# A change to a kernel

A Trainium2 kernel in raw Bass. Each change is traced through the code before it is run; then its result is given, and at the end why.

## The inputs

From the reference program:

~~~python
D_MODEL = 1024
BATCH = 1
SEQ = 256
DEPTH = 2
MEM_LEN = 256
CONV_DIM = 512
CONV_WIDTH = 3
MLA_HEADS = 8
QK_NOPE_DIM = 64
QK_ROPE_DIM = 32
V_HEAD_DIM = 64
Q_RANK = 384
KV_RANK = 256
ROPE_BASE = 10000.0
Q_BLOCK = 128
XATTN_HEADS = 4
XATTN_HEAD_DIM = D_MODEL // XATTN_HEADS
N_EXPERTS = 64
TOP_K = 8
N_GROUPS = 8
TOPK_GROUPS = 4
EXPERT_DIM = 256
SHARED_DIM = 256
ROUTE_SCALE = 2.5
LN_EPS = 1e-5
RMS_EPS = 1e-6
DEEPNORM_ALPHA = (2 * DEPTH) ** 0.25
DEEPNORM_BETA = (8 * DEPTH) ** -0.25
IN_SPLIT_SIZES = (CONV_DIM, CONV_DIM, CONV_DIM, Q_RANK, KV_RANK, QK_ROPE_DIM, D_MODEL, D_MODEL)
IN_DIM = 3 * CONV_DIM + Q_RANK + KV_RANK + QK_ROPE_DIM + 2 * D_MODEL
kernel_name = 'hybrid_conv_mla_memxattn_moe_deepnorm'
~~~

The reference program's inputs, by name, type and shape:

~~~text
x: float32 [1, 256, 1024]
mem: float32 [1, 256, 1024]
positions: int32 [1, 256]
w_in: float32 [2, 1024, 4256]
w_conv: float32 [2, 3, 1, 512]
w_conv_out: float32 [2, 512, 1024]
q_norm: float32 [2, 384]
w_uq: float32 [2, 384, 768]
kv_norm: float32 [2, 256]
w_uk: float32 [2, 256, 512]
w_uv: float32 [2, 256, 512]
w_attn_out: float32 [2, 512, 1024]
w_mix_out: float32 [2, 1024, 1024]
ln1_g: float32 [2, 1024]
ln1_b: float32 [2, 1024]
w_xq: float32 [2, 1024, 1024]
w_xk: float32 [2, 1024, 1024]
w_xv: float32 [2, 1024, 1024]
w_xo: float32 [2, 1024, 1024]
ln2_g: float32 [2, 1024]
ln2_b: float32 [2, 1024]
w_router: float32 [2, 1024, 64]
router_bias: float32 [2, 64]
w_gate: float32 [2, 64, 1024, 256]
w_up: float32 [2, 64, 1024, 256]
w_down: float32 [2, 64, 256, 1024]
ws_gate: float32 [2, 1024, 256]
ws_up: float32 [2, 1024, 256]
ws_down: float32 [2, 256, 1024]
ln3_g: float32 [2, 1024]
ln3_b: float32 [2, 1024]
~~~

## The kernel

This version passes the check below. Parts that the changes do not touch are left out, as marked.

~~~python
from contextlib import ExitStack
import numpy as np
import concourse.bass as bass
from concourse import mybir
ALU = mybir.AluOpType
ACT = mybir.ActivationFunctionType
AX_X = mybir.AxisListType.X
F32 = mybir.dt.float32
F32R = mybir.dt.float32r
I32 = mybir.dt.int32
P = 128
D_MODEL = 1024
SEQ = 256
DEPTH = 2
# ... lines 15 to 30 left out
GROUPS = 8
# ... lines 32 to 39 left out
TT = SEQ // P
KC = D_MODEL // P
BANK = 512
SLOT = KC * BANK
RING = 6
UNITS = 8
# ... lines 46 to 51 left out
SLOTS = 32
PAIRS = EXPERTS // 2
BATCH = 4
BODY_PAIRS = 2 * BATCH
BODIES = PAIRS // BODY_PAIRS
FIRST_BANKS = (0, 1, 2)
GATE_BANK, UP_BANK = 3, 0
RING_USES = 3 * BODY_PAIRS // UNITS
PADDED = EXPERTS + 2 * BATCH
# ... lines 61 to 82 left out
def job(stage, i=0):
# ... lines 84 to 99 left out
def build_trunk(nc, x, mem, positions, w_in, w_conv, w_conv_out, q_norm, w_uq, kv_norm, w_uk, w_uv,
                w_attn_out, w_mix_out, ln1_g, ln1_b, w_xq, w_xk, w_xv, w_xo, ln2_g, ln2_b,
                w_router, router_bias, w_gate, w_up, w_down, ws_gate, ws_up, ws_down, ln3_g, ln3_b, out):
    with ExitStack() as ctx:
        def sb(name, shape, dt=F32):
            return ctx.enter_context(nc.sbuf_tensor(name, shape, dt))
        def sem(name):
            return ctx.enter_context(nc.semaphore(name))
# ... lines 108 to 112 left out
        slot_gate = sb("slot_gate", [P, 2, BATCH])
# ... lines 114 to 117 left out
        earlier = tables[:, (DEPTH + 1) * N_PAR:]
        ident_r = sb("ident_r", [P, P], F32R)
        iota = sb("iota", [P, SLOTS])
# ... lines 121 to 141 left out
        stats = sb("stats", [P, TT, 12])
# ... lines 143 to 150 left out
        out_hi = sb("out_hi", [P, D_MODEL], F32R)
        sel = sb("sel", [P, BATCH, 2, TT, SLOTS], F32R)
        sel_gate = sb("sel_gate", [P, BATCH, 2, TT, SLOTS])
        out_lo = sb("out_lo", [P, D_MODEL], F32R)
        selT = sb("selT", [P, 2, BATCH, P], F32R)
# ... lines 156 to 182 left out
        S = view(6 * K, HEADS, 3 * P)
# ... lines 184 to 219 left out
        xg = view(2 * K, KC, BATCH, P)
# ... lines 221 to 229 left out
        gated = hidden[:, :].rearrange("p (k t) -> p k t", k=BATCH)
# ... lines 231 to 235 left out
        moe_sum = [ctx.enter_context(nc.psum_tensor(f"moe_sum{b}", [P, BANK], F32)) for b in range(4)]
# ... lines 237 to 254 left out
        filled = [sem(f"filled{b}") for b in range(WORK)]
        taken = [sem(f"taken{b}") for b in range(WORK)]
        act_order = sem("act_order")
        dve_order = sem("dve_order")
        pool_order = sem("pool_order")
        x_hi_ready = sem("x_hi_ready")
        x_split_ready = sem("x_split_ready")
        lead_loaded = sem("lead_loaded")
        next_half_loaded = sem("next_half_loaded")
        early_down_loaded = sem("early_down_loaded")
        last_up_loaded = sem("last_up_loaded")
        last_rows_loaded = sem("last_rows_loaded")
        shared_gate_read = sem("shared_gate_read")
        seeded = sem("seeded")
        squares_ready = sem("squares_ready")
        qk_ready = sem("qk_ready")
        conv_ready = sem("conv_ready")
        max_ready = sem("max_ready")
        exp_ready = sem("exp_ready")
        probs_ready = sem("probs_ready")
        y_ready = sem("y_ready")
        rstd_ready = sem("rstd_ready")
        moments_ready = sem("moments_ready")
        ln_rstd_ready = sem("ln_rstd_ready")
        ln_shift_ready = sem("ln_shift_ready")
        norm_ready = [sem("norm_ready_0"), sem("norm_ready_1")]
        ln_loaded = sem("ln_loaded")
        ln_applied = sem("ln_applied")
        first_applied = sem("first_applied")
        layer_done = sem("layer_done")
        xmax_ready = sem("xmax_ready")
        xprobs_ready = sem("xprobs_ready")
        chosen_ready = sem("chosen_ready")
        routing_ready = sem("routing_ready")
        shared_down = sem("shared_down")
        sel_ready = sem("sel_ready")
        sel_gate_ready = sem("sel_gate_ready")
        gate_up_done = sem("gate_up_done")
        silu_ready = sem("silu_ready")
        hid_ready = sem("hid_ready")
        gated_filled = sem("gated_filled")
        gated_ready = sem("gated_ready")
        selT_ready = sem("selT_ready")
        slot_gate_ready = sem("slot_gate_ready")
        hidT_filled = sem("hidT_filled")
        hidT_ready = sem("hidT_ready")
        gather_filled = [sem("gather_filled_a"), sem("gather_filled_b")]
        gather_ready = [sem("gather_ready_a"), sem("gather_ready_b")]
        down_filled = [sem("down_filled_0"), sem("down_filled_1")]
        hi_ready = [sem("hi_ready_0"), sem("hi_ready_1")]
        lo_ready = [sem("lo_ready_0"), sem("lo_ready_1")]
        straight_done = sem("straight_done")
        scattered = sem("scattered")
        out_stored = sem("out_stored")
        def alone(eng, s, value):
            eng.wait_ge(s, value)
            eng.sem_inc(passed, 1)
        def ordered(eng, s):
            n, last = [0], [None]
            def step(ins):
                n[0] += 1
                last[0] = (s, n[0])
                return ins.then_inc(s, 1)
            def tell(ins, semaphore, value):
                last[0] = (semaphore, value)
                return ins.then_inc(semaphore, 1)
            def take(ins, l, stage, i=0):
                b, k = job(stage, i)
                return tell(ins, taken[b], l * BANK_USES[b] + k)
            def settle():
                if last[0]:
                    eng.wait_ge(*last[0])
            def restart():
                if n[0]:
                    eng.wait_ge(s, n[0])
                    eng.sem_clear(s)
                n[0], last[0] = 0, None
            return step, tell, take, settle, restart
        def wait_filled(eng, l, stage, i=0):
            b, n = job(stage, i)
            eng.wait_ge(filled[b], l * BANK_USES[b] + n)
            return work[b]
        def wait_taken(eng, l, stage, count=None, first=0):
            last = {}
            for i in range(first, JOBS[stage] if count is None else first + count):
                b, n = job(stage, i)
                last[b] = n
            for b, n in last.items():
                eng.wait_ge(taken[b], l * BANK_USES[b] + n)
        def gathers_on(j):
            return j is not None and j < LONG_BODIES - 1
        def in_pieces(q, j):
            return j is None and q == BODY_PAIRS - 1
        def in_ring(l, n):
            return n % LONG if n < LONG_ENDS[l] else (n - LONG_ENDS[l]) % UNITS
        def order_of(l, j, m):
            n = j * 3 * BODY_PAIRS + m
            return n + AHEAD_UNITS if l < DEPTH - 1 and j >= AHEAD_AT else n
        def ahead_order(i):
            return AHEAD_AT * 3 * BODY_PAIRS + i
        def uses_of(l, n):
            return sum(in_ring(l, i) == in_ring(l, n) for i in range(n + 1))
        def place_of(l, m, j):
            if j is None:
                return m % UNITS, m // UNITS + 1
            n = order_of(l, j, m)
# ... lines 361 to 366 left out
        def snap(eng, value):
            return value if isinstance(value, int) else eng.snap(value)
        def chunks(slot, k, n, at=0):
# ... lines 370 to 376 left out
        def _(sp):
# ... lines 378 to 456 left out
            def wait_unit_read(m, pairs, halves):
                q, part = divmod(m - UNITS, 3)
                if part == 2:
                    alone(sp, down_filled[1], snap(sp, pairs + (q + 1)))
                else:
                    alone(sp, gate_up_done, snap(sp, halves + (2 * q + part + 1)))
            def wait_place_read(l, n, base):
# ... lines 464 to 470 left out
                q, part = divmod(last, 3)
                if part == 2:
                    alone(sp, down_filled[1], snap(sp, (base + 1) * BODY_PAIRS + (q + 1)))
                else:
                    alone(sp, gate_up_done, snap(sp, (base + 1) * (2 * BODY_PAIRS) + (2 * q + part + 1)))
            more, start = sp.alloc_register("sp_rounds"), sp.alloc_register("sp_start")
            base = 0
            for l in range(DEPTH):
                for n, name in enumerate(LOADS):
                    s = n % RING
                    if n < RING:
                        wait_unit_read(UNITS * RING_USES + s, base * BODY_PAIRS, base * (2 * BODY_PAIRS))
# ... lines 483 to 489 left out
                    for i, (dst, src) in enumerate(sources(name, l, s)):
# ... lines 491 to 510 left out
                def load_unit(m, pair_first, j=None, experts=range(2)):
                    u, (q, part) = place_of(l, m, j)[0], divmod(m, 3)
                    if in_pieces(q, j) and part == 1:
                        load_up_in_turn(u, pair_first)
                        return
                    if in_pieces(q, j) and part == 2:
                        load_rows_in_turn(u, pair_first)
                        return
                    for i in experts:
                        dst = unit[u][:, i * SLOT // 2:(i + 1) * SLOT // 2]
                        src = (e_gate, e_up, e_down)[part][bass.ds(pair_first + i, 1)].rearrange("o p k n -> (o p) (k n)")
# ... lines 522 to 536 left out
                first = [l * EXPERTS + 2 * q for q in range(BODY_PAIRS)]
# ... lines 538 to 569 left out
                def load_body(body, pair_firsts):
                    pairs, halves = snap(sp, (body + 1) * BODY_PAIRS), snap(sp, (body + 1) * (2 * BODY_PAIRS))
# ... lines 572 to 574 left out
                def load_ahead(i, w):
# ... lines 576 to 579 left out
                    for half in range(2):
                        ks = slice(half * KC // 2, (half + 1) * KC // 2)
                        sp.dma_start(dst[:, ks], src[:, ks]).then_inc(slot_loaded[in_ring(l, n)], 16)
                def firsts(i):
                    return [l * EXPERTS + i * (2 * BODY_PAIRS) + 2 * q for q in range(BODY_PAIRS)]
# ... lines 585 to 603 left out
                alone(sp, down_filled[1], snap(sp, (base + LONG_BODIES + 1) * BODY_PAIRS))
# ... lines 605 to 609 left out
            for half in range(2):
                cols = slice(half * BANK, (half + 1) * BANK)
# ... lines 612 to 615 left out
        def _(pool):
# ... lines 617 to 621 left out
            step(pool.iota(iota[:, :], pattern=[[1, SLOTS]], base=0, channel_multiplier=0,
# ... lines 623 to 632 left out
            for j, w in enumerate((ln1_g, ln1_b, ln2_g, ln2_b, ln3_g, ln3_b)):
# ... lines 634 to 638 left out
            def inverse_root(dst, src, ready):
                pool.tensor_tensor(dst, src, minus_half[:, :], ALU.pow).then_inc(ready, 1)
# ... lines 641 to 686 left out
        def _(pe):
# ... lines 688 to 710 left out
            def accumulate(dst, pairs, arrived=None):
                for k, (a, b) in enumerate(pairs):
# ... lines 713 to 731 left out
            pe.sem_inc(gate_up_done, 2 * BODY_PAIRS)
            pe.sem_inc(down_filled[1], BODY_PAIRS)
# ... lines 734 to 737 left out
            def write_whole(bank):
                for k in range(BANK // P):
                    pe.matmul(moe_sum[bank][:, k * P:(k + 1) * P], ident_r[:, :], ident_r[:, :],
                              start=(k == 0), stop=(k == BANK // P - 1), skip_group_check=True)
# ... lines 742 to 778 left out
            def by_feature(l, stage, i, src, weights, at=0, arrived=None, count=2):
                w = open_job(l, stage, i)
                k = weights.shape[1]
                for m in range(count):
                    cols = slice(at + m * P, at + (m + 1) * P)
# ... lines 784 to 791 left out
            done = 0
            for l in range(DEPTH):
                base = done
# ... lines 795 to 806 left out
                for i in range(2):
                    own_keys(l, "xk0", s, i, first_weights if l == 0 and i == 0 else None)
                    if l == 0 and i == 0:
                        pe.wait_ge(small_loaded, SMALL_LOADS * 16)
                        pe.transpose(moe_sum[0][:, 0:N_ROWS], par_rows[0:N_ROWS, :], ident[0:N_ROWS, 0:N_ROWS]
# ... lines 812 to 827 left out
                for i, blocks in enumerate(([(cqn, 0), (cqn, 1)], [(cqn, 2)], [(ckvn, 0), (ckvn, 1)])):
                    w = open_job(l, "rankT", i)
                    for j, (src, c) in enumerate(blocks):
# ... lines 831 to 881 left out
                for i in range(2):
# ... lines 883 to 885 left out
                    for pair in range(2):
                        for half in range(2):
                            h = 4 * i + 2 * pair + half
                            dst = w[half * V_DIM:(half + 1) * V_DIM, pair * SEQ:(pair + 1) * SEQ]
                            vh = slice(h * V_DIM, (h + 1) * V_DIM)
# ... lines 891 to 972 left out
                def share(t, w, part):
                    weights = chunks(slot, KC, EXPERT_DIM, (part // 2) * SLOT // 2)
                    cols = slice((part % 2) * P, (part % 2 + 1) * P)
                    return accumulate(w[:, part * P:(part + 1) * P],
# ... lines 977 to 986 left out
                for part in range(3):
                    mm = share(1, w, part)
                    if part == 1:
# ... lines 990 to 997 left out
                def add_shared(t, half, c):
# ... lines 999 to 1001 left out
                    return pe.matmul(moe_sum[2 * t + half][:, :], shared_cols(c, t),
                                     w_down_sb[:, c, half * BANK:(half + 1) * BANK],
                                     start=False, stop=False, skip_group_check=True)
# ... lines 1005 to 1012 left out
                def gather(c, bank):
                    dst = work[bank][:, :].rearrange("p (k t s) -> p k t s", t=TT, s=SLOTS)
                    for t in range(TT):
                        src = sel[:, :, :, t, :].rearrange("p k e s -> p (k e) s")
                        for part in (x_hi, x_lo):
                            mm = pe.matmul(dst[:, :, t, :], part[:, t, c * P:(c + 1) * P], src,
                                           start=(part is x_hi), stop=(part is x_lo))
                    mm.then_inc(gather_filled[c % 2], 1)
                def transpose_gated(bank):
                    for k in range(BATCH):
# ... lines 1023 to 1045 left out
                def scatter(b, k, order):
                    for part in (out_hi, out_lo):
                        for q, half in order:
                            rows = slice(q * SLOTS, (q + 1) * SLOTS)
                            mm = pe.matmul(moe_sum[2 * (q % TT) + half][:, :], selT[rows, b, k, :],
                                           part[rows, half * BANK:(half + 1) * BANK],
                                           start=False, stop=False, skip_group_check=True)
                    return mm
                def scatter_straight(b, k, pairs):
                    for half in range(2):
                        pe.wait_ge(hi_ready[half], pairs)
                        pe.wait_ge(lo_ready[half], pairs)
                    scatter(b, k, ((0, 0), (1, 0), (2, 1), (3, 1))).then_inc(straight_done, 1)
                def scatter_crossed(b, k, pairs):
                    pe.wait_ge(straight_done, pairs)
                    scatter(b, k, ((2, 0), (3, 0), (0, 1), (1, 1))).then_inc(scattered, 1)
                def expert_body(body, j=None):
                    loaded = [snap(pe, units_used(u, l, base, body, j) * 32) for u in (0, RING, UNITS)]
                    pairs = snap(pe, body * BODY_PAIRS)
                    batch = snap(pe, body * 2)
                    selections = snap(pe, body * 2 + l)
                    if j is None:
# ... lines 1068 to 1070 left out
                        def finish_last():
                            scatter_straight(1, BATCH - 1, pairs)
                            scatter_crossed(1, BATCH - 1, pairs)
                        gather_first(batch, finish_last)
                    for q in range(BODY_PAIRS):
                        b, k = q // BATCH, q % BATCH
# ... lines 1077 to 1091 left out
                        for part in range(2):
                            if part == 1 and head:
                                pe.wait_ge(gather_ready[0], chunks_taken)
                            if part == 1 and k == 3 and early:
                                pe.wait_ge(gated_ready, batch + (b + 2))
                            if part == 1 and l < DEPTH - 1 and j == AHEAD_AT and q == 0:
                                pe.wait_ge(memory_taken, 2 * AHEAD_UNITS)
                            arrived = wait_unit(3 * q + part).rearrange("p (e k n) -> p e k n", e=2, k=KC)
                            cols = slice(part * EXPERT_DIM, (part + 1) * EXPERT_DIM)
                            for c in range(KC):
                                if part == 1 and in_pieces(q, j) and c == KC // 2:
                                    pe.wait_ge(last_up_loaded, pieces)
                                if part == 0 and k == 0:
                                    pe.wait_ge(gather_ready[c % 2], (batch + b) * (KC // 2) + (c // 2 + 1))
                                for e in range(2):
                                    w = arrived[:, e, c, :]
                                    if leads and part == 0 and e == 0:
                                        w = lead.rearrange("p w (k n) -> p w k n", k=KC // 2)[:, c // (KC // 2), c % (KC // 2), :]
                                    rows = slice(e * TT * SLOTS, (e + 1) * TT * SLOTS)
                                    mm = pe.matmul(work[(GATE_BANK, UP_BANK)[part]][rows, cols], gathered_pair(b, c, k)[:, rows], w,
# ... lines 1112 to 1115 left out
                        if scatters:
                            if k == 1:
                                pe.wait_ge(selT_ready, batch + (b + 1))
                            scatter_straight((b - (k == 0)) % 2, (k - 1) % BATCH, pairs + q)
# ... lines 1120 to 1129 left out
                        if scatters:
                            scatter_crossed((b - (k == 0)) % 2, (k - 1) % BATCH, pairs + q)
# ... lines 1132 to 1135 left out
                        if in_pieces(q, j):
                            wd = wd_unit.rearrange("p (e k n) -> p e k n", e=2, k=2)
                            for c in range(2):
                                if c == 1:
                                    pe.wait_ge(last_rows_loaded, pieces)
                                for half in range(2):
                                    for e in range(2):
                                        rows = slice(e * TT * SLOTS, (e + 1) * TT * SLOTS)
                                        mm = pe.matmul(work[1 + half][rows, :], hidT[:, c, rows],
# ... lines 1145 to 1147 left out
                                        mm.then_inc(down_filled[half], 1)
                            continue
                        for half in range(2):
                            w = work[1 + half]
                            if half == 1 and early:
                                pe.wait_ge(gather_ready[1], (batch + (b + 1)) * (KC // 2) + (k + 1))
                            for c in range(2):
                                for e in range(2):
                                    rows = slice(e * TT * SLOTS, (e + 1) * TT * SLOTS)
                                    wd = wd_unit.rearrange("p (e k n) -> p e k n", e=2, k=2)
                                    mm = pe.matmul(w[rows, :], hidT[:, c, rows], wd[:, e, c, half * BANK:(half + 1) * BANK],
                                                   start=(c == 0), stop=(c == 1))
                            mm.then_inc(down_filled[half], 1)
                        if k == 2 and early:
                            pe.wait_ge(sel_gate_ready, selections + (b + 2))
                            transpose_gated(UP_BANK)
                def memory_ahead():
                    weights = []
                    for i in range(AHEAD_UNITS):
                        u, n = in_ring(l, ahead_order(i)), uses_of(l, ahead_order(i))
                        credit = DENSE_USES if u < RING else DEPTH
                        pe.wait_ge(slot_loaded[u], (credit + n) * 32)
                        weights.append(unit[u].rearrange("p (k n) -> p k n", k=KC))
                        for part in range(2):
                            bank = (GATE_BANK, UP_BANK)[part]
                            if i == 0 and part == 0:
                                pe.wait_ge(gather_ready[0], (base + AHEAD_AT) * 2 * (KC // 2) + KC // 2)
                            if i == 1:
                                pe.wait_ge(memory_taken, part + 1)
                            if i == 0:
                                for m in range(2):
                                    cols = slice((2 * part + m) * P, (2 * part + m + 1) * P)
                                    mm = accumulate(work[bank][:, m * SEQ:(m + 1) * SEQ],
                                                    [(weights[0][:, c, cols], memT[:, c, :]) for c in range(KC)])
                            else:
                                mm = accumulate(work[bank][:, :],
                                                [(memT[:, c, part * P:(part + 1) * P], weights[1][:, c, :])
                                                 for c in range(KC)])
                            mm.then_inc(memory_filled, 1)
                    pe.wait_ge(memory_taken, 2 * AHEAD_UNITS - 1)
                for j in range(LONG_BODIES):
                    if j == AHEAD_AT and l < DEPTH - 1:
                        memory_ahead()
                    expert_body(snap(pe, base + j), j)
                pe.reg_mov(more, 1)
                pe.reg_mov(start, LONG_BODIES)
                with pe.Fori(0, more) as r:
                    with pe.Fori(start, BODIES) as i:
                        expert_body(pe.snap(base + r * BODIES + i))
                    pe.reg_mov(start, 0)
# ... lines 1198 to 1205 stand in the diff
            act.dma_start(pos_i[:, :], positions.rearrange("o (t p) -> p (o t)", p=P),
                           allow_slow_non_contiguous=True).then_inc(small_loaded, 16)
            for at, w in ((PAR_Q, q_norm), (PAR_KV, kv_norm), (PAR_CONV, w_conv.rearrange("l w o d -> l (w o d)"))):
                v = w.rearrange("l (c p) -> l c p", p=P)
                for n in range(DEPTH):
                    first = n * PAR_LN + at
                    act.dma_start(par_rows[first:first + v.shape[1], :], v[n]).then_inc(small_loaded, 16)
            for b in (1, 3):
                act.wait_ge(filled[b], 1)
                act.copy(memT[:, 2 * b:2 * b + 2, :], work[b][:, :].rearrange("p (c t) -> p c t", c=2)
                         ).then_inc(taken[b], 1)
            act.wait_ge(angles_ready, 1)
            act.activation(sin[:, :, :], ang[:, 3, :].rearrange("p (t f) -> p t f", t=TT), ACT.Sin)
            act.activation(cos[:, :, :], ang[:, 3, :].rearrange("p (t f) -> p t f", t=TT), ACT.Sin,
                           scale=0.5).then_inc(sines_ready, 1)
            def norm_transposed(l, stage, which):
                for i in (0, 2):
                    w = wait_filled(act, l, stage, i)
                    for c in range(2):
                        k = PAR_LN + 2 * which * KC + 2 * i + c
                        ins = act.activation(XT[:, 2 * i + c, :], w[:, c * SEQ:(c + 1) * SEQ], ACT.Identity,
                                             scale=par[:, k:k + 1], bias=par[:, k + KC:k + KC + 1])
                        if c == 0:
                            step(ins)
                    take(ins, l, stage, i)
            def tile_transposed(l, stage, which, t):
                w = wait_filled(act, l, stage, 2 * t)
                for c in range(KC // 2):
                    k = PAR_LN + 2 * which * KC + c
                    ins = act.activation(XT[:, c, t * P:(t + 1) * P], w[:, c * P:(c + 1) * P], ACT.Identity,
                                         scale=par[:, k:k + 1], bias=par[:, k + KC:k + KC + 1])
                    if c < KC // 2 - 1:
                        step(ins)
                take(ins, l, stage, 2 * t)
            def normalize(l, which, tiles=range(TT)):
                for t in tiles:
                    act.wait_ge(ln_shift_ready, l * 6 + (2 * which + t + 1))
                    if which == 2:
                        for half in range(2):
                            act.activation(XN[:, t, half * BANK:(half + 1) * BANK], moe_sum[2 * t + half][:, :],
                                           ACT.Identity, scale=ln_rstd[:, t:t + 1], bias=ln_shift[:, t:t + 1]
                                           ).then_inc(norm_ready[half], 1)
                        continue
                    act.activation(XN[:, t, 0:BANK], X[:, t, 0:BANK], ACT.Identity, scale=ln_rstd[:, t:t + 1],
                                   bias=ln_shift[:, t:t + 1]).then_inc(norm_ready[0], 1)
            def take_xk(l, half):
                for i in range(2):
                    w = wait_filled(act, l, f"xk{half}", i)
                    if l > 0:
                        take(act.copy(xkT_own[:, 2 * half + i, :], w[:, 0:MEM_LEN]), l, f"xk{half}", i)
# ... lines 1256 to 1260 left out
            done = 0
            for l in range(DEPTH):
                base = done
# ... lines 1264 to 1266 left out
                for i, (stage, n) in enumerate((("cq", Q_RANK), ("cq", Q_RANK), ("ckv", KV_RANK), ("ckv", KV_RANK))):
# ... lines 1268 to 1297 left out
                def exps(g):
                    act.wait_ge(max_ready, l * 2 + (g + 1))
                    for h in range(4 * g, 4 * g + 4):
                        for t, cols in ((0, slice(0, P)), (1, slice(P, 3 * P))):
# ... lines 1302 to 1326 left out
                for h in range(X_HEADS):
                    act.wait_ge(xmax_ready, l * X_HEADS + (h + 1))
                    w = wait_filled(act, l, "xscores", h)
                    for t in range(TT):
                        cols = slice(t * MEM_LEN, (t + 1) * MEM_LEN)
# ... lines 1332 to 1345 left out
                def seed(t):
                    for half in range(2):
                        ins = act.copy(moe_sum[2 * t + half][:, :], X[:, t, half * BANK:(half + 1) * BANK])
# ... lines 1349 to 1368 left out
                def take_gather(b, c, bank, count):
                    act.wait_ge(gather_filled[c % 2], count)
                    act.copy(gathered(b, c), work[bank][:, :].rearrange("p (k n) -> p k n", k=BATCH)
                             ).then_inc(gather_ready[c % 2], 1)
                def take_gated(bank, count):
                    act.wait_ge(gated_filled, count)
                    act.copy(gated, work[bank][:, :].rearrange("p (k t) -> p k t", k=BATCH)).then_inc(gated_ready, 1)
# ... lines 1376 to 1382 left out
                def expert_body(body, j):
                    pairs = snap(act, body * BODY_PAIRS)
                    halves = snap(act, body * (2 * BODY_PAIRS))
# ... lines 1386 to 1388 left out
                    for q in range(BODY_PAIRS):
                        b, k = q // BATCH, q % BATCH
                        early = b == 0 or gathers_on(j)
                        act.wait_ge(gate_up_done, halves + 2 * (BODY_PAIRS + q) + 1)
# ... lines 1393 to 1399 left out
                        for half in range(2):
                            act.wait_ge(down_filled[half], pairs + (q + 1 + BODY_PAIRS * half))
                            act.copy(out_hi[:, half * BANK:(half + 1) * BANK], work[1 + half][:, :]
                                     ).then_inc(hi_ready[half], 1)
# ... lines 1404 to 1427 left out
                done = act.value_load(bodies[0:1, l + 1:l + 2], min_val=BODIES * (l + 1), max_val=4 * BODIES * DEPTH)
# ... lines 1429 to 1431 left out
        def _(dve):
            step, tell, take, settle, restart = ordered(dve, dve_order)
            def then(ins):
                step(ins)
                settle()
            dve.wait_ge(ident_ready, 1)
            dve.tensor_copy(ident_r[:, :], ident[:, :]).then_inc(ident_r_ready, 1)
            for b in (0, 2):
                dve.wait_ge(filled[b], 1)
                dve.tensor_copy(memT[:, 2 * b:2 * b + 2, :], work[b][:, :].rearrange("p (c t) -> p c t", c=2)
                                ).then_inc(taken[b], 1)
            step(dve.memset(par[:, PAR_LN + 4 * KC:PAR_LN + 5 * KC], 1.0))
            step(dve.memset(par[:, PAR_LN + 5 * KC:PAR_LN + 6 * KC], 0.0))
            dve.wait_ge(x_loaded, 16)
            for t in range(TT):
                for half in range(2):
                    cols = slice(half * BANK, (half + 1) * BANK)
                    dve.tensor_copy(XN[:, t, cols], X[:, t, cols]).then_inc(norm_ready[half], 1)
            dve.wait_ge(small_loaded, SMALL_LOADS * 16)
            dve.wait_ge(consts_ready, 2)
            dve.wait_ge(rows_filled, 1)
            step(dve.tensor_copy(par_all[:, :, 0:PAR_LN], moe_sum[0][:, 0:N_ROWS].rearrange("p (l n) -> p l n", l=DEPTH)))
            then(dve.tensor_copy(pos_f, pos_i[:, :]))
            a3 = [ang[:, i, :].rearrange("p (t f) -> p t f", t=TT) for i in range(4)]
            then(dve.tensor_tensor(a3[0], pos_f.unsqueeze(2).to_broadcast([P, TT, HALF_ROPE]),
                                   inv_freq[:, :].unsqueeze(1).to_broadcast([P, TT, HALF_ROPE]), ALU.mult))
            step(dve.tensor_scalar(before_group, iota[:, 0:GROUPS].unsqueeze(1).to_broadcast([P, GROUPS, GROUPS]),
                                   1.0, None, ALU.mult))
            settle()
            step(dve.tensor_tensor(before_group, before_group,
                                   iota[:, 0:GROUPS].unsqueeze(2).to_broadcast([P, GROUPS, GROUPS]), ALU.is_lt))
            magic = 1.5 * 2.0 ** 23
            then(dve.tensor_scalar(ang[:, 1, :], ang[:, 0, :], 1.0 / (2.0 * np.pi), magic, ALU.mult, ALU.add))
            then(dve.tensor_scalar(ang[:, 1, :], ang[:, 1, :], -magic, None, ALU.add))
            c1 = 6.28125
            c2 = float(np.float32(np.floor((2 * np.pi - c1) * 2.0 ** 19) / 2.0 ** 19))
            c3 = float(np.float32(2 * np.pi - c1 - c2))
            for src, dst, c in ((0, 2, c1), (2, 4, c2), (4, 5, c3)):
                then(dve.scalar_tensor_tensor(out=ang[:, dst, :], in0=ang[:, 1, :], scalar=-c, in1=ang[:, src, :],
                                              op0=ALU.mult, op1=ALU.add))
            dve.tensor_scalar(ang[:, 3, :], ang[:, 5, :], 3.1415925, -3.1415925, ALU.min, ALU.max
                              ).then_inc(angles_ready, 1)
            dve.wait_ge(sines_ready, 1)
            then(dve.tensor_tensor(cos[:, :, :], cos[:, :, :], cos[:, :, :], ALU.mult))
            then(dve.tensor_scalar(cos[:, :, :], cos[:, :, :], -2.0, 1.0, ALU.mult, ALU.add))
            restart()
            def add_and_normalize(l, stage, which, between=None):
                dve.wait_ge(ln_applied, l * 3 + which + 1)
                def shift(t):
                    dve.wait_ge(ln_rstd_ready, l * 6 + (2 * which + t + 1))
# ... lines 1482 to 1489 stand in the diff
                        if stage:
                            w = wait_filled(dve, l, stage, 2 * t + half)
                            take(dve.scalar_tensor_tensor(out=X[:, t, cols], in0=X[:, t, cols], scalar=ALPHA,
                                                          in1=w[:, :], op0=ALU.mult, op1=ALU.add),
                                 l, stage, 2 * t + half)
                            settle()
                        step(dve.bn_stats(stats[:, t, 6 * half:6 * half + 6],
                                          X[:, t, cols] if stage else moe_sum[2 * t + half][:, :]))
                    settle()
                    step(dve.bn_aggr(moments[:, 2 * t:2 * t + 2], stats[:, t, :]))
                    settle()
                    tell(dve.tensor_scalar(moments[:, 2 * t + 1:2 * t + 2], moments[:, 2 * t + 1:2 * t + 2],
                                           LN_EPS if stage else LN_EPS / ALPHA ** 2, None, ALU.add), moments_ready,
                         l * 6 + (2 * which + t + 1))
                    if stage:
                        shift(t)
                        tell(dve.tensor_scalar(XN[:, t, BANK:], X[:, t, BANK:], moments[:, 2 * t:2 * t + 1],
                                               ln_rstd[:, t:t + 1], ALU.subtract, ALU.mult),
                             norm_ready[1], l * 6 + (2 * which + t + 3))
                if stage:
                    return
                if l < DEPTH - 1:
                    shift(0)
                    shift(1)
                    return
                dve.wait_ge(ln_loaded, (l * 3 + 3) * 32)
                settle()
                for half in range(2):
                    cols = slice(half * BANK, (half + 1) * BANK)
                    step(dve.scalar_tensor_tensor(out=centred[:, cols], in0=moe_sum[half][:, :],
                                                  scalar=moments[:, 0:1], in1=gb[:, 0, cols],
                                                  op0=ALU.subtract, op1=ALU.mult))
                shift(0)
                shift(1)
                settle()
                tell(dve.scalar_tensor_tensor(out=X[:, 0, :], in0=centred, scalar=ln_rstd[:, 0:1],
                                              in1=gb[:, 1, :], op0=ALU.mult, op1=ALU.add), layer_done, 1)
                for half in range(2):
                    cols = slice(half * BANK, (half + 1) * BANK)
                    dve.wait_ge(norm_ready[half], l * 6 + 7)
                    step(dve.tensor_tensor(X[:, 1, cols], XN[:, 1, cols], gb[:, 0, cols], ALU.mult))
                settle()
                for half in range(2):
                    cols = slice(half * BANK, (half + 1) * BANK)
                    tell(dve.tensor_tensor(X[:, 1, cols], X[:, 1, cols], gb[:, 1, cols], ALU.add), layer_done, half + 2)
            def norm_transposed(l, stage, which):
                for i in (1, 3):
                    w = wait_filled(dve, l, stage, i)
                    for c in range(2):
                        k = PAR_LN + 2 * which * KC + 2 * i + c
# ... lines 1540 to 1555 left out
            done = 0
            for l in range(DEPTH):
                base = done
# ... lines 1559 to 1576 left out
                for i, chunks_of in enumerate(([(cqT, 0), (cqT, 1)], [(cqT, 2)], [(ckvT, 0), (ckvT, 1)])):
                    w = wait_filled(dve, l, "rankT", i)
                    for j, (dst, c) in enumerate(chunks_of):
# ... lines 1580 to 1634 left out
                def maxima(g):
# ... lines 1636 to 1639 left out
                    hs = slice(4 * g, 4 * g + 4)
# ... lines 1641 to 1645 left out
                def normalize(g):
                    hs = slice(4 * g, 4 * g + 4)
# ... lines 1648 to 1665 left out
                for i in range(4):
                    w = wait_filled(dve, l, "ya", i)
                    cs = slice(2 * i, 2 * i + 2)
# ... lines 1669 to 1671 left out
                for i in range(4):
                    w = wait_filled(dve, l, "yb", i)
                    cs = slice(2 * i, 2 * i + 2)
# ... lines 1675 to 1712 left out
                def share(t):
                    dve.wait_ge(shared_act_ready, l * TT + (t + 1))
                    w = wait_filled(dve, l, "shared", t)
                    cols = slice(t * P, (t + 1) * P)
# ... lines 1717 to 1722 left out
                for t in range(TT):
# ... lines 1724 to 1726 left out
                    rows = slice(t * GROUPS, (t + 1) * GROUPS)
                    step(dve.tensor_tensor(cmp_a[:, rows, :], other, own, ALU.is_gt))
                    then(dve.tensor_tensor(cmp_b[:, rows, :], other, own, ALU.is_equal))
                    then(dve.tensor_tensor(cmp_b[:, rows, :], cmp_b[:, rows, :], before_group, ALU.mult))
                    then(dve.tensor_tensor(cmp_a[:, rows, :], cmp_a[:, rows, :], cmp_b[:, rows, :], ALU.add))
# ... lines 1732 to 1751 left out
                def build_sel(first):
                    dve.tensor_tensor(
                        sel[:, :, :, :, :].rearrange("p k e t s -> p (k e t) s"),
                        pos[:, first, :].rearrange("p e t -> p (e t)").unsqueeze(2).to_broadcast([P, 2 * BATCH * TT, SLOTS]),
                        iota[:, :].unsqueeze(1).to_broadcast([P, 2 * BATCH * TT, SLOTS]), ALU.is_equal
                    ).then_inc(sel_ready, 1)
                def build_gated(first, count):
                    alone(dve, sel_ready, count)
                    dve.tensor_tensor(
                        sel_gate[:, :, :, :, :].rearrange("p k e t s -> p (k e t) s"),
                        sel[:, :, :, :, :].rearrange("p k e t s -> p (k e t) s").bitcast(F32),
                        gates[:, first, :].rearrange("p e t -> p (e t)").unsqueeze(2).to_broadcast([P, 2 * BATCH * TT, SLOTS]),
                        ALU.mult).then_inc(sel_gate_ready, 1)
                def take_gated(b, count):
                    dve.wait_ge(gated_ready, count)
                    dve.tensor_scalar(selT[:, b, :, :], gated, 0.0, None, ALU.is_gt).then_inc(selT_ready, 1)
                    dve.tensor_reduce(slot_gate[:, b, :], gated, AX_X, ALU.add).then_inc(slot_gate_ready, 1)
                def take_gather(b, c, bank, count):
                    dve.wait_ge(gather_filled[1], count)
                    dve.tensor_copy(gathered(b, c), work[bank][:, :].rearrange("p (k n) -> p k n", k=BATCH)
                                    ).then_inc(gather_ready[1], 1)
                dve.wait_ge(seeded, l * TT + TT)
                build_sel(slice(0, 2 * BATCH))
                share(1)
                step(dve.tensor_scalar(pos[:, EXPERTS:PADDED, :], pos[:, 0:2 * BATCH, :], -float(SLOTS), None, ALU.add))
# ... lines 1777 to 1783 left out
                then(dve.tensor_copy(gates[:, EXPERTS:PADDED, :], gates[:, 0:2 * BATCH, :]))
                build_gated(slice(0, 2 * BATCH), snap(dve, base * 2 + (l + 1)))
# ... lines 1786 to 1791 left out
                then(dve.tensor_scalar(busiest[:, 1:2], busiest[:, 0:1], float(SLOTS), 1.0, ALU.is_gt, ALU.add))
                for n in range(2, P // SLOTS):
                    then(dve.tensor_scalar(busiest[:, 2:3], busiest[:, 0:1], float(n * SLOTS), None, ALU.is_gt))
# ... lines 1795 to 1797 left out
                then(dve.scalar_tensor_tensor(out=bodies_f[:, 1:2], in0=busiest[0:1, 1:2], scalar=float(BODIES),
                                              in1=bodies_f[:, 0:1], op0=ALU.mult, op1=ALU.add))
                tell(dve.tensor_copy(bodies[:, l + 1:l + 2], bodies_f[:, 1:2]), routing_ready, l + 1)
                restart()
                def expert_body(body, i, j):
                    pairs = snap(dve, body * BODY_PAIRS)
                    halves = snap(dve, body * (2 * BODY_PAIRS))
                    batch = snap(dve, body * 2)
                    selections = snap(dve, body * 2 + l)
                    upcoming = [bass.ds(i * (4 * BATCH) + (b + 1) * 2 * BATCH, 2 * BATCH) for b in range(2)]
                    if j is None:
                        upcoming = [bass.ds(dve.snap(i * (4 * BATCH) + (b + 1) * 2 * BATCH, min_val=0,
                                                     max_val=PADDED - 2 * BATCH), 2 * BATCH) for b in range(2)]
                        gather_first(batch)
                    for q in range(BODY_PAIRS):
                        b, k = q // BATCH, q % BATCH
                        early = b == 0 or gathers_on(j)
                        if k == 0:
                            dve.wait_ge(gather_filled[1], (batch + (b + 1)) * (KC // 2))
                            build_sel(upcoming[b])
                            dve.wait_ge(slot_gate_ready, batch + (b + 1))
                        dve.wait_ge(silu_ready, pairs + (q + 1))
                        dve.wait_ge(gate_up_done, halves + 2 * (BODY_PAIRS + q + 1))
                        dve.scalar_tensor_tensor(out=hid, in0=hid, scalar=slot_gate[:, b, k:k + 1],
                                                 in1=work[UP_BANK][:, EXPERT_DIM:2 * EXPERT_DIM],
                                                 op0=ALU.mult, op1=ALU.mult).then_inc(hid_ready, 1)
                        dve.wait_ge(hidT_filled, pairs + (q + 1))
                        dve.tensor_copy(hidT, work[UP_BANK][:, 0:2 * P].rearrange("p (c s) -> p c s", c=2)
                                        ).then_inc(hidT_ready, 1)
                        if k == 1:
                            build_gated(upcoming[b], selections + (b + 2))
                        for half in range(2):
                            cols = slice(half * BANK, (half + 1) * BANK)
                            dve.wait_ge(hi_ready[half], pairs + (q + 1))
                            dve.tensor_tensor(out_lo[:, cols], work[1 + half][:, :], out_hi[:, cols].bitcast(F32),
                                              ALU.subtract).then_inc(lo_ready[half], 1)
                        if k == 2 and early:
                            take_gated(1 - b, batch + (b + 2))
                with dve.Fori(0, LONG_BODIES - 1) as i:
                    expert_body(dve.snap(base + i), i, 0)
                expert_body(snap(dve, base + (LONG_BODIES - 1)), LONG_BODIES - 1, LONG_BODIES - 1)
                dve.reg_mov(more, 1)
                dve.reg_mov(start, LONG_BODIES)
                with dve.Fori(0, more) as r:
                    with dve.Fori(start, BODIES) as i:
                        expert_body(dve.snap(base + r * BODIES + i), i, None)
                    dve.reg_mov(start, 0)
                    dve.wait_ge(sel_gate_ready, (base + (r + 1) * BODIES) * 2 + (l + 1))
                    then(dve.tensor_scalar(pos[:, :, :], pos[:, :, :], -float(SLOTS), None, ALU.add))
                    restart()
# ... lines 1848 to 1854 stand in the diff
        "w_attn_out", "w_mix_out", "ln1_g", "ln1_b", "w_xq", "w_xk", "w_xv", "w_xo", "ln2_g", "ln2_b",
        "w_router", "router_bias", "w_gate", "w_up", "w_down", "ws_gate", "ws_up", "ws_down", "ln3_g", "ln3_b"]
def kernel(**inputs):
    import numpy as _np
    import concourse.bacc as _bacc
    from concourse import mybir as _mybir
    from concourse.bass_utils import run_bass_kernel_spmd as _run
    nc = _bacc.Bacc("TRN2", target_bir_lowering=False, num_devices=1)
    arrays, args = {}, []
    for name in _INS:
        a = _np.ascontiguousarray(inputs[name])
        arrays[f"in_{name}"] = a
        args.append(nc.dram_tensor(f"in_{name}", a.shape, _mybir.dt.from_np(a.dtype), kind="ExternalInput").ap())
    args.append(nc.dram_tensor("out_0", inputs["x"].shape, _mybir.dt.float32, kind="ExternalOutput").ap())
    build_trunk(nc, *args)
    r = _run(nc, [arrays], core_ids=[0])
    return r.results[0]["out_0"]
~~~

## The check

Each version is built for the chip and then run in the instruction-level simulator with its race detector on. The run must end, and the outputs must be finite and agree with the reference within bounds. A version can fail by a data race, a semaphore race, a deadlock, NaN or inf, wrong values, a read of memory that it has not written, or a refusal by the build. The simulator fills memory that was never written with NaN and refuses most reads of bytes that still belong to an earlier tile.

## Change 1, to the kernel above

~~~diff
--- before.py
+++ after.py
@@ -1198,8 +1198,15 @@
                     alone(pe, routing_ready, l + 1)
                     pe.reg_load(more, rounds[0:1, bass.ds(l, 1)])
                 done = pe.value_load(bodies[0:1, l + 1:l + 2], min_val=BODIES * (l + 1), max_val=4 * BODIES * DEPTH)
-                scatter_straight(1, BATCH - 1, done * BODY_PAIRS)
-                scatter_crossed(1, BATCH - 1, done * BODY_PAIRS)
+                for half in range(2):
+                    for part, ready in ((out_hi, hi_ready[half]), (out_lo, lo_ready[half])):
+                        pe.wait_ge(ready, done * BODY_PAIRS)
+                        for q in range(2 * TT):
+                            rows = slice(q * SLOTS, (q + 1) * SLOTS)
+                            mm = pe.matmul(moe_sum[2 * (q % TT) + half][:, :], selT[rows, 1, BATCH - 1, :],
+                                           part[rows, half * BANK:(half + 1) * BANK],
+                                           start=False, stop=False, skip_group_check=True)
+                    mm.then_inc((straight_done, scattered)[half], 1)
         @block.scalar
         def _(act):
             step, tell, take, settle, restart = ordered(act, act_order)
@@ -1482,8 +1489,14 @@
                     dve.scalar_tensor_tensor(out=ln_shift[:, t:t + 1], in0=moments[:, 2 * t:2 * t + 1], scalar=-1.0,
                                              in1=ln_rstd[:, t:t + 1], op0=ALU.mult, op1=ALU.mult
                                              ).then_inc(ln_shift_ready, 1)
+                if not stage:
+                    for half, summed in enumerate((straight_done, scattered)):
+                        dve.wait_ge(summed, snap(dve, done * BODY_PAIRS))
+                        for t in range(TT):
+                            if half == 0 or t == 0:
+                                step(dve.bn_stats(stats[:, t, 6 * half:6 * half + 6], moe_sum[2 * t + half][:, :]))
                 for t in range(TT):
-                    for half in range(2):
+                    for half in range(2) if stage else range(t, 2 * t):
                         if between and t == 1 and half == 1:
                             between()
                         cols = slice(half * BANK, (half + 1) * BANK)
@@ -1848,7 +1861,6 @@
                     alone(dve, routing_ready, l + 1)
                     dve.reg_load(more, rounds[0:1, bass.ds(l, 1)])
                 done = dve.value_load(bodies[0:1, l + 1:l + 2], min_val=BODIES * (l + 1), max_val=4 * BODIES * DEPTH)
-                dve.wait_ge(scattered, done * BODY_PAIRS)
                 add_and_normalize(l, None, 2)
                 restart()
 _INS = ["x", "mem", "positions", "w_in", "w_conv", "w_conv_out", "q_norm", "w_uq", "kv_norm", "w_uk", "w_uv",
~~~

### Trace

1. The hunks, in order.
   - PE tail, after `done = pe.value_load(...)`: the calls `scatter_straight(1, BATCH - 1, ...)` and `scatter_crossed(1, BATCH - 1, ...)` become a loop over `half`, then `(out_hi, hi_ready)`/`(out_lo, lo_ready)`, then `q` in 0..3. It touches `moe_sum[0..3]`, `selT[rows, 1, 3, :]`, `out_hi`, `out_lo`, `straight_done` and `scattered`. The wait `pe.wait_ge(straight_done, pairs)` goes.
   - DVE `add_and_normalize`: for `stage` None, new waits on `straight_done` and `scattered`, with three early `bn_stats` into `stats`.
   - DVE loop header: `range(2) if stage else range(t, 2 * t)`.
   - DVE call site: `dve.wait_ge(scattered, done * BODY_PAIRS)` is removed.

2. Waits before the new PE reads. Half 0 waits `hi_ready[0]`, then reads `out_hi[rows, 0:512]`; it waits `lo_ready[0]`, then reads `out_lo[rows, 0:512]`. Half 1 does the same with index 1 and columns 512:1024. The ACT copy writes `out_hi` half by half with `.then_inc(hi_ready[half], 1)`, and DVE writes `out_lo` likewise with `lo_ready[half]`. The value `done * BODY_PAIRS` matches what the removed calls passed as `pairs`. Each half needs only its own columns, so the narrower waits cover the operands. `selT[:, 1, 3, :]` is batch slot 1, pair 3, as before; the earlier pairs of that batch already read the same `selT` fill after `selT_ready`. This closes.

3. Sums. The old pair covered (0,0),(1,0),(2,1),(3,1) and (2,0),(3,0),(0,1),(1,1), for hi and lo. The new loop covers all q and half for hi and lo: 16 matmuls, each once. All use `start=False`, so each accumulates on the bits already set. The arithmetic set is unchanged.

4. Counts. The old tail added one to `straight_done` and one to `scattered`. The new line `mm.then_inc((straight_done, scattered)[half], 1)` adds one to `straight_done` for half 0 and one to `scattered` for half 1. The old DVE wait for `scattered` at `done * BODY_PAIRS` and the old PE wait for `straight_done` at `pairs` show that both reach `done * 8` exactly after the tail. The new DVE waits can therefore be met, and not one increment early. PE's own waits here are on ACT and DVE work from the expert bodies, which precedes the DVE waits. No cycle appears.

5. PE bank use by row tile. `rows = slice(q * SLOTS, (q + 1) * SLOTS)` with `SLOTS = 32` gives K=32 operands that start at partitions 0, 32, 64 and 96: four row tiles. Output is 128 partitions by 512 fp32, a whole bank over all quadrants. Destinations are `moe_sum[2 * (q % TT) + half]` with `TT = 2`.
   - Old straight: q=0 to bank 0, q=1 to bank 2, q=2 to bank 1, q=3 to bank 3. In the lo part each tile returns to its own bank. No bank sees two row tiles.
   - Old crossed: q=2 to bank 0, q=3 to bank 2, q=0 to bank 1, q=1 to bank 3, issued only after `pe.wait_ge(straight_done, pairs)`, so the first set has completed.
   - New half 0, hi: q=0 (rows 0:32) to bank 0, q=1 (32:64) to bank 2, q=2 (64:96) to bank 0, q=3 (96:128) to bank 2.
   - New half 1, hi: q=0 to bank 1, q=1 to bank 3, q=2 to bank 1, q=3 to bank 3.

6. Is anything between q=0 and q=2 that makes the first finish? The inner loop computes `rows` and issues `pe.matmul`; the only wait, `pe.wait_ge(ready, ...)`, stands before the q loop. Between them is one matmul on row tile 1. The Trainium skill's TensorE page says that matmuls in distinct row groups run concurrently, with starts about 4 ns apart, while an N=512 stream takes over 200 ns. So q=2 starts writing bank 0 while q=0 is still writing it.

7. Does PE order excuse it? The TensorE page gives in-order start and in-order end for matmuls, which makes an increment on the last one sound, but in-order ends do not prevent overlap. The Trainium skill's PSUM page says that different row tiles may not access the same bank at the same time, that software must synchronise them, and that two TensorE writes from different row tiles of one tiling mode into one bank and quadrant raise the collision error, at four or more fp32 columns. Here there are 512 columns and all four quadrants. The suspicion stands: bank 0 is hit by row tiles 0 and 2, bank 2 by 1 and 3, and half 1 repeats this on banks 1 and 3.

8. The hi to lo boundary: hi q=2 writes bank 0, then lo q=0 writes bank 0 from another row tile. `lo_ready[half]` is a DVE result of earlier down products; it depends on no new scatter matmul. If already met, it does not separate them. This is the same fault, less certain.

9. The preceding in-body crossed scatter for pair 6 writes bank 0 from row tile 2, before the tail's row tile 0. The tail waits on `hi_ready[0]`, fed by `down_filled` of pair 7, whose down matmuls follow that crossed scatter in the PE order. In-order completion closes that place.

10. DVE reads. After `straight_done`, `bn_stats` reads `moe_sum[0]` and `moe_sum[2]` while PE writes 1 and 3. Each `moe_sum` tensor is `[P, BANK]` fp32, exactly one 2 KiB bank, so engines do not meet in a bank. The increment sits on half 0's last matmul, and ends are in order, so banks 0 and 2 are final. After `scattered`, banks 1 and 3 are read. This closes.

11. `stats` filling. The early loop writes `stats[:, 0, 0:6]`, `stats[:, 1, 0:6]`, `stats[:, 0, 6:12]`. For t=0, `range(0, 0)` is empty, then `settle()` waits on the last step before `bn_aggr`. For t=1, `range(1, 2)` writes `stats[:, 1, 6:12]` from `moe_sum[3]` before its `settle()`. All 12 columns of both tiles are written first. With `stage` set, `range(2)` is unchanged.

12. The removed call-site wait: `done` is an enclosing variable rebound by `dve.value_load` just before `add_and_normalize(l, None, 2)`, so `snap(dve, done * BODY_PAIRS)` sees the loaded value. The `scattered` wait moved inside, ahead of any read of banks 1 and 3. This closes.

13. Weighing. The DVE half is ordered and complete; the counts and values agree. The PE half drops the wait that kept different row tiles out of one bank, and in every layer's tail q=0 and q=2 write bank 0 with nothing ordering them. That overlap follows from back-to-back issue on any schedule. The forecast is an unordered PSUM access between TensorE row tiles, reported first at half 0, q=2.

Verdict before the run: it fails with a data race (chance of passing: 12 in 100).

### Result

The version failed with a data race.

~~~text
PsumBankConflict: PSUM bank conflict (core 0): PE WRITE(moe_sum0) and the earlier PE WRITE(moe_sum0) both use PSUM bank 4, partitions 0-31, and nothing orders them: the earlier instruction is PE instruction #3058 and engine PE is only synchronized with PE instructions through #3055. PSUM collision: two Tensor Engine matmuls from different row tiles (stationary operands at SBUF partitions 0 and 64, tiling mode 32x128) write the same PSUM bank quadrant (partitions 0-127 and 0-127) without ordering. The PE array runs different row tiles of one tiling mode concurrently; on trn2 this is NRT error 1004 (PSUM_COLLISION) at 4 or more fp32 columns per matmul and silently wrong sums at 1-2 columns.
Prior Instruction I-5695 :  PE Matmult wait:S[hi_ready_0]>=R[PE_tmp_5692] out=[dt.float32@moe_sum0_set:[[512, 128], [1, 512]]] in=[dt.float32r@out_hi_set:[[1024, 32], [1, 512]], dt.float32r@selT_set+896:[[1024, 32], [1, 128]]] start_tensor_calc=False stop_tensor_calc=False tile_size=(32, 128) tile_position=(0, 0) 
Current Instruction I-5697 :  PE Matmult out=[dt.float32@moe_sum0_set:[[512, 128], [1, 512]]] in=[dt.float32r@out_hi_set+65536:[[1024, 32], [1, 512]], dt.float32r@selT_set+66432:[[1024, 32], [1, 128]]] start_tensor_calc=False stop_tensor_calc=False tile_size=(32, 128) tile_position=(64, 0) 
~~~

## Trying a fix

Steps 5 to 7 found this fault: I-5695 is half 0, q=0, row tile 0, and I-5697 is q=2, row tile 64, both writing `moe_sum0`. Each half needs q=0 and q=1 finished, hi and lo, before q=2 and q=3 start.

~~~diff
--- before.py
+++ after.py
@@ -305,4 +305,5 @@
         lo_ready = [sem("lo_ready_0"), sem("lo_ready_1")]
         straight_done = sem("straight_done")
+        low_rows_done = sem("low_rows_done")
         scattered = sem("scattered")
         out_stored = sem("out_stored")
@@ -1200,11 +1201,16 @@
                 done = pe.value_load(bodies[0:1, l + 1:l + 2], min_val=BODIES * (l + 1), max_val=4 * BODIES * DEPTH)
                 for half in range(2):
-                    for part, ready in ((out_hi, hi_ready[half]), (out_lo, lo_ready[half])):
-                        pe.wait_ge(ready, done * BODY_PAIRS)
-                        for q in range(2 * TT):
-                            rows = slice(q * SLOTS, (q + 1) * SLOTS)
-                            mm = pe.matmul(moe_sum[2 * (q % TT) + half][:, :], selT[rows, 1, BATCH - 1, :],
-                                           part[rows, half * BANK:(half + 1) * BANK],
-                                           start=False, stop=False, skip_group_check=True)
+                    for first_q in (0, TT):
+                        if first_q:
+                            mm.then_inc(low_rows_done, 1)
+                            pe.wait_ge(low_rows_done, 2 * l + half + 1)
+                        for part, ready in ((out_hi, hi_ready[half]), (out_lo, lo_ready[half])):
+                            if first_q == 0:
+                                pe.wait_ge(ready, done * BODY_PAIRS)
+                            for q in range(first_q, first_q + TT):
+                                rows = slice(q * SLOTS, (q + 1) * SLOTS)
+                                mm = pe.matmul(moe_sum[2 * (q % TT) + half][:, :], selT[rows, 1, BATCH - 1, :],
+                                               part[rows, half * BANK:(half + 1) * BANK],
+                                               start=False, stop=False, skip_group_check=True)
                     mm.then_inc((straight_done, scattered)[half], 1)
         @block.scalar
~~~

Within each pass a bank sees one row tile, and the wait on the new semaphore separates the two passes, including the hi to lo boundary. The semaphore rises once per half, so 2 * l + half + 1 is exact. All 16 matmuls and both old completion counts remain. The risks are one more semaphore and an unseen fault in the moved DVE reads, whose counts and `stats` columns nevertheless recount correctly. Chance of passing: 86 in 100.

The patched version passed the check.

The run confirms that the PE tail and the moved DVE `bn_stats` reads pass together; the patched version was not run on a chip, and neither hunk was tested alone. The patch cures the fault. In each half one completion wait separates the row tiles that share a bank. It gives up issuing the `out_hi` matmuls of q=2 and q=3 before `lo_ready[half]`. The try's "Each half needs q=0 and q=1 finished, hi and lo" is one order that works, not the only one: for these matmuls the rule needs a completion wait or an explicit drain only where a bank passes from one row tile to another, and the removed calls met it with another order.

## Why change 1 failed

The deciding rule is on the Trainium skill's PSUM page: different row tiles must not write one PSUM bank at the same time, and software must order them. The removed code obeyed it: `((0, 0), (1, 0), (2, 1), (3, 1))` gave each row tile its own bank, and `pe.wait_ge(straight_done, pairs)` preceded the crossed set. A chip would be harmed: the page measures error 1004 at four or more fp32 columns, and these matmuls write 512.

The trace in hindsight. The forecast was right, by the right cause. Steps 5 to 7 decided it.

Step 8's "less certain" understates the fault: `lo_ready[half]` does not depend on the tail's hi matmuls, so no wait orders hi q=2 before lo q=0, whether or not the lo wait is already met. Only their overlap in time depends on when that wait is met. No run shows it, since the first pair stopped this one. The patched version orders it too: in each half, q=0 and q=1 run for hi and lo before the wait on `low_rows_done`, and q=2 and q=3 run for hi and lo after it.

Step 13's "on any schedule" goes slightly past what is measured, but the wait is absent on every schedule. Step 2's selT claim is supported by the printed `pe.wait_ge(selT_ready, batch + (b + 1))` at `k == 1`, though the lines that set `scatters` are left out.

To carry over. When matmuls from different row tiles are reordered, list the PSUM bank and quadrants that each one writes. Wherever a bank and quadrant pass from one row tile to another of the same tiling mode, require an explicit drain or a wait that can be met only after the earlier write has completed, directly or through other engines as in step 9; program order on TensorE does not supply it.
